# A change to a kernel

A Trainium2 kernel in raw Bass. Each change is traced through the code before it is run; then its result is given, and at the end why.

## The inputs

From the reference program:

~~~python
D_MODEL = 1024
BATCH = 1
SEQ = 512
DEPTH = 1
MIX_WIDTH = D_MODEL
SSM_WIDTH = MIX_WIDTH // 2
SSM_GROUP = 16
SSM_GROUPS = SSM_WIDTH // SSM_GROUP
SSM_STATE = 64
ATTN_WIDTH = MIX_WIDTH - SSM_WIDTH
HEAD_DIM = 64
N_Q_HEADS = ATTN_WIDTH // HEAD_DIM
N_KV_HEADS = 2
Q_PER_KV = N_Q_HEADS // N_KV_HEADS
KV_WIDTH = N_KV_HEADS * HEAD_DIM
IN_WIDTH = SSM_WIDTH + ATTN_WIDTH + 2 * KV_WIDTH
WINDOW = 128
BLOCK = 128
ROPE_DIM = HEAD_DIM // 4
ROPE_THETA = 500000.0
D_FF = -(-8 * D_MODEL // (3 * 256)) * 256
NORM_EPS = 1e-6
DT_MIN = 1e-3
DT_MAX = 1e-1
MASK_VALUE = -1e30
DEPTH_2 = 2
N_MIXERS = 2
N_ATTN_LAYERS = (DEPTH_2 + 1) // 2
N_HGRN_LAYERS = DEPTH_2 // 2
ATTN_HEAD_DIM = 64
ATTN_HEADS = D_MODEL // ATTN_HEAD_DIM
DILATED_PATTERNS = ((128, 1), (512, 4), (2048, 16))
N_GROUPS = len(DILATED_PATTERNS)
ROPE_THETA_2 = 10000.0
HGRN_EXPAND = 128
HGRN_HEADS = D_MODEL // HGRN_EXPAND
HGRN_DK = HGRN_EXPAND
HGRN_DV = D_MODEL // HGRN_HEADS
HGRN_CHUNK = 64
def setup_inputs(seed=0):
    out = dict(first_inputs(seed))
    for name, value in second_inputs(seed + 1).items():
        if name != "x":
            out[name + "_2"] = value
    return out
def setup_inputs(seed=0):
    import zlib
    import numpy as np
    out = dict(_drawn_inputs(seed))
    spreads = {}
    factors = {'ssm_lambda_re': 200.0,
     'b_glu': 5.164,
     'attn_sinks': 7.005,
     'hgrn_norm_g_2': 67.866,
     'lb_logits_2': 8.0,
     'ssm_lambda_im': 35.104,
     'ssm_log_dt': 40.856,
     'ssm_b_re': 48.376,
     'ssm_b_im': 48.768,
     'ssm_c_re': 48.768,
     'ssm_c_im': 48.928}
    for name, (base, spread) in spreads.items():
        noise = np.random.default_rng([zlib.crc32(name.encode()), seed]).standard_normal(out[name].shape)
        drawn = base * np.exp(spread * noise) if base else spread * noise
        out[name] = __import__('jax').numpy.asarray(drawn.astype(out[name].dtype))
    for name, factor in factors.items():
        out[name] = (out[name] * factor).astype(out[name].dtype)
    return out
~~~

## The kernel

This version passes the check below. Parts that the changes do not touch are left out, as marked.

~~~python
from contextlib import ExitStack
import numpy as np
import concourse.bass as bass
from concourse import mybir
P = 128
T = 512
D = 1024
DC = D // P
TB = T // P
CLASSES = 4
assert CLASSES == TB
HALF = 512
# ... lines 13 to 20 left out
HEAD_PAIRS = 8
GROUPS = 3
PAIR_TILES = 3 * GROUPS
CHUNK = 64
HG_HEADS = 8
SLAB = 2048
# ... lines 27 to 39 left out
        self.name, self.slab0, self.tile0, self.slabs = name, slab0, tile0, slabs
# ... lines 41 to 43 left out
        self.before = before
        self.cum = [0]
# ... lines 46 to 66 left out
STAGES = plan()
# ... lines 68 to 72 left out
def build(nc, w, x_in, gains_in, lam_in, sink_in, bc_in, c_in, pos_in, iota_in, const_in, freq_in, mask_in, rope2_in,
# ... lines 74 to 78 left out
    KB = 1024
    RAW_AT = base
    WH_AT = RAW_AT + 16 * KB
    WL_AT = WH_AT + 16 * KB
    XH_AT = WL_AT + 16 * KB
    XL_AT = XH_AT + 16 * KB
    H_AT = XL_AT + 16 * KB
    Y_AT = H_AT + 16 * KB
    BIG_AT = Y_AT + 16 * KB
# ... lines 88 to 97 left out
    raw = at("raw", RAW_AT, [2, SLAB])
    w_hi = at("w_hi", WH_AT, [2, SLAB], f32r)
    w_lo = at("w_lo", WL_AT, [2, SLAB], f32r)
    x_hi = at("x_hi", XH_AT, [DC, T], f32r)
    x_lo = at("x_lo", XL_AT, [DC, T], f32r)
# ... lines 103 to 137 left out
    o_class = at("o_class", BIG_AT + 58 * KB, [2, 2, CLASSES, 66])
# ... lines 139 to 189 left out
    o_far = at("o_far", where["root"], [2, TB, 66])
# ... lines 191 to 205 left out
    def chunk(buf, c):
        if isinstance(c, int):
# ... lines 208 to 215 left out
    NTH_SPREAD = {name: k for k, name in enumerate(SPREAD)}
# ... lines 217 to 223 left out
    XB = counts([("w_in", 8), ("w_glu", 4), ("w_out", 8), ("gate_up", 8), ("attn_in", 8), ("attn_out", 8),
                 ("up_a", 8), ("hgrn_in", 8), ("hgrn_out", 8), ("up_h", 8)])
# ... lines 226 to 236 left out
    SK = {name: k for k, (name, _) in enumerate(SUMS)}
# ... lines 238 to 240 left out
    ACC = {name: k for k, (name, _) in enumerate(ACCS)}
    MEANS = {name: k for k, (name, _) in enumerate(ACCS[2:])}
    PR = {name: k for k, name in enumerate(
        ["lr", "dt", "z", "k", "f", "e", "two_k", "em1", "mag", "th", "r", "r_turn", "r_hi", "r_lo", "sin", "sin_half",
         "c1", "am1", "ai", "den", "nr", "ni", "fr", "fi", "t0", "t1", "mag2", "mag4"])}
    def sem(name):
# ... lines 247 to 252 stand in the diff
    xhi_ready = sem("xhi_ready")
    xlo_ready = sem("xlo_ready")
    y_ready = sem("y_ready")
    merge_ready = sem("merge_ready")
# ... lines 257 to 308 left out
    vtok_ready = sem("vtok_ready")
    s2_done, max2_ready, p2_ready = sem("s2_done"), sem("max2_ready"), sem("p2_ready")
    s2_seen = sem("s2_seen")
    p2t_done = sem("p2t_done")
    p2t_ready = sem("p2t_ready")
    far_ready = sem("far_ready")
    mix_half, mix_exp = sem("mix_half"), sem("mix_exp")
    sums_sent = sem("sums_sent")
    joined = sem("joined")
    o2_done, o2_ready = sem("o2_done"), sem("o2_ready")
    o2t_done = sem("o2t_done")
    rope2_ready = sem("rope2_ready")
    hm_ready = sem("hm_ready")
    lb_half, lb_exp = sem("lb_half"), sem("lb_exp")
    dec_ready = sem("dec_ready")
    a_done, a_ready = sem("a_done"), sem("a_ready")
    ht_done, ht_ready = sem("ht_done"), sem("ht_ready")
    kv_done, st_ready = sem("kv_done"), sem("st_ready")
    oh_done, oh_ready = sem("oh_done"), sem("oh_ready")
    out_done = sem("out_done")
# ... lines 329 to 335 stand in the diff
                    (1, 5), (1, 6), (1, 7))
    W_IN_BANKS = (0, 1, 4, 5)
    TURN_FROM = 4
    GLU_BANKS = (0, 1, 2, 1)
    BLOCKS1 = [(b, min(b, 1) + 1) for b in range(TB)]
# ... lines 341 to 345 left out
    def joins(p, j):
        return j == 3 and not (isinstance(p, int) and p == 1)
    def widest(st):
        return max(st.body) * st.kc * P
    def next_width(st, c):
        own = c < len(st.body) - 1 or st.trips > 1
        after = [s for s in STAGES.values() if s.before is st] if c == len(st.body) - 1 else []
        return max([widest(st)] * own + [widest(s) for s in after])
    def first(i):
        return isinstance(i, int) and i == 0
    def four_banks(st, t):
        return ((st.tile0 % 2, (st.tile0 + 1) % 2, 2, 3))[t % 4]
    def pair_bank(st, p, sub, j):
        return four_banks(st, j) if first(p) else (st.tile0 + 9 * sub + j) % 2
    def bank_of(st, t):
        return four_banks(st, t) if st.name in PAIRED + OUT_PAIRED else (st.tile0 + t) % 2
    def read_before(before, st, t):
        return max((u + 1 for u in range(before.tiles) if bank_of(before, u) == bank_of(st, t)), default=0)
    def run(eng, st, body):
        if st.trips == 1:
            body(0, False)
        elif st is LAST:
# ... lines 368 to 373 left out
    with nc.Block() as block:
        @block.sync
        def _(sp):
            def load_x():
                for half in range(2):
                    sp.dma_start(x_raw[:, 4 * half:4 * half + 4, :], x_in[:, 4 * half:4 * half + 4, :]) \
                      .then_inc(x_ready[half], 16)
            for name, st in STAGES.items():
                def load(i, last, st=st, src=w[name]):
                    for c, tiles in enumerate(st.body):
                        n = st.slab0 + c + len(st.body) * i
                        slot, width = (st.slab0 + c) % 2, tiles * st.kc * P
                        if st.slab0 + c >= 2:
                            sp.wait_ge(wlo_ready, n - 1)
                        row = c + len(st.body) * i
                        part = src[row, :, 0:width] if isinstance(row, int) else \
                            src[ds(row, 1), :, 0:width].rearrange("a p n -> p (a n)")
                        sp.dma_start(raw[:, slot, 0:width], part).then_inc(raw_ready[slot], 16)
                        if st.slab0 + c == 0:
                            load_x()
                with_loop = st.trips > 1
                if with_loop:
                    with sp.Fori(0, st.trips) as i:
                        load(i, False)
                else:
                    load(0, False)
            for c in range(DC):
                sp.wait_ge(result_ready, c + 1)
                sp.dma_start(out[:, c, :], h[:, c, :]).then_inc(out_done, 16)
            sp.wait_ge(out_done, 16 * DC)
        @block.gpsimd
        def _(pool):
            for pads in (ab_re, ab_neg, ca_re, ca_im):
                last = pool.memset(pads[:, :, :, :], 0.0)
# ... lines 408 to 410 left out
            def accumulate(name, event):
                for c in range(DC - 1):
                    pool.wait_ge(y_ready, YB[event] + c + 1)
                    last = pool.tensor_tensor(acc_sq if c else acc, y[:, c, :], y[:, c, :], ALU.mult)
                    if c:
                        pool.drain()
                        last = pool.tensor_tensor(acc, acc, acc_sq, ALU.add)
                    if c < DC - 2:
# ... lines 419 to 430 stand in the diff
            send(0, 0)
            with pool.Fori(0, HEAD_PAIRS // 2 - 1) as i:
                send(2 * i + 1, 1)
                send(2 * i + 2, 0)
            send(HEAD_PAIRS - 1, 1)
        @block.tensor
        def _(pe):
            def slab(st, c, i, xs=None):
                slot, per = (st.slab0 + c) % 2, st.cum[-1]
                pe.wait_ge(wlo_ready, st.slab0 + c + 1 + len(st.body) * i)
                hi, lo = xs or (x_hi, x_lo)
                for m in range(st.body[c]):
                    t = st.cum[c] + m
                    if st.name in PAIRED:
                        pe.wait_ge(tile_free[st.reader], st.free0 + t - 3 + per * i)
                    elif first(i) and t < 2:
                        bank_read(st, t)
                    elif st.free0 + t >= 2:
                        pe.wait_ge(tile_free[st.reader], st.free0 + t - 1 + per * i)
                    o = ps[:, bank_of(st, t), :]
                    for k in range(st.kc):
                        a = (m * st.kc + k) * P
                        pe.matmul(o, w_lo[:, slot, a:a + P], hi[:, k, :], start=k == 0, stop=False)
                        pe.matmul(o, w_hi[:, slot, a:a + P], lo[:, k, :], start=False, stop=False)
                        last = pe.matmul(o, w_hi[:, slot, a:a + P], hi[:, k, :], start=False, stop=k == st.kc - 1)
                    last.then_inc(tile_done, 1)
# ... lines 457 to 464 left out
            def first_slab(st, xs, ready, before, beside=None, chunks=None):
                slot, chunks = st.slab0 % 2, chunks or range(st.kc)
                if 0 in chunks:
                    pe.wait_ge(wlo_ready, st.slab0 + 1)
                hi, lo = xs or (x_hi, x_lo)
                for k in chunks:
# ... lines 471 to 477 stand in the diff
                        pe.matmul(o, w_hi[:, slot, a:a + P], lo[:, k, :], start=False, stop=False)
                        last = pe.matmul(o, w_hi[:, slot, a:a + P], hi[:, k, :], start=False, stop=last_one)
                        if last_one:
                            last.then_inc(tile_done, 1)
                    if beside:
                        beside(k)
            def first_pair(st, ready, before, beside=None):
                pe.wait_ge(wlo_ready, st.slab0 + 1)
                for c, k in PAIR_ORDER:
                    slot = (st.slab0 + c) % 2
                    if c == 0:
                        pe.wait_ge(ready, before + k + 1)
                    elif k == 0:
                        pe.wait_ge(wlo_ready, st.slab0 + 2)
                    for m in range(2):
# ... lines 493 to 495 left out
                        pe.matmul(o, w_lo[:, slot, a:a + P], x_hi[:, k, :], start=k == 0, stop=False)
                        pe.matmul(o, w_hi[:, slot, a:a + P], x_lo[:, k, :], start=False, stop=False)
                        last = pe.matmul(o, w_hi[:, slot, a:a + P], x_hi[:, k, :], start=False, stop=k == DC - 1)
                        if k == DC - 1:
                            last.then_inc(tile_done, 1)
                    if beside:
                        beside(c, k)
            def out_chunk(st, xs, c, k):
                slot = (st.slab0 + c) % 2
                pe.wait_ge(xlo_ready, XB[st.name] + k + 1)
                if k == 0:
                    pe.wait_ge(wlo_ready, st.slab0 + c + 1)
                hi, lo = xs
                for m in range(2):
                    if (c, k) == (0, 0):
                        pe.wait_ge(tile_free[st.reader], st.free0 + m - 1)
                    o, a = ps[:, bank_of(st, 2 * c + m), :], (m * DC + k) * P
                    pe.matmul(o, w_lo[:, slot, a:a + P], hi[:, k, :], start=k == 0, stop=False)
                    pe.matmul(o, w_hi[:, slot, a:a + P], lo[:, k, :], start=False, stop=False)
                    last = pe.matmul(o, w_hi[:, slot, a:a + P], hi[:, k, :], start=False, stop=k == DC - 1)
                    if k == DC - 1:
                        last.then_inc(tile_done, 1)
            def dense(name, operand=None, xs=None, hid=None, beside=None, begun=0):
                st = STAGES[name]
                if name in PAIRED:
                    read_out(st.before, st)
                    first_pair(st, xlo_ready, XB[operand], beside)
# ... lines 523 to 596 left out
            def w_in_slab(c):
                slot = (st.slab0 + c) % 2
                pe.wait_ge(wlo_ready, st.slab0 + c + 1)
                for m in range(2):
# ... lines 601 to 613 left out
                    last.then_inc(tile_done, 1)
# ... lines 615 to 647 left out
            pe.wait_ge(tile_free["dve"], STAGES["w_in"].tiles - 2)
# ... lines 649 to 672 left out
            with pe.Fori(0, 2) as i:
# ... lines 674 to 696 left out
                def glu_part(s):
                    m = s // 2
                    slot = (glu_st.slab0 + m // 2) % 2
                    if s == 0:
                        pe.wait_ge(xlo_ready, XB["w_glu"] + glu_st.kc)
                    if s % 4 == 0:
                        pe.wait_ge(wlo_ready, glu_st.slab0 + m // 2 + 1 + 2 * i)
# ... lines 704 to 711 left out
                    if s % 2:
                        last.then_inc(tile_done, 1)
# ... lines 714 to 761 left out
            def scores2(pa, old, b):
                near = NEAR2[b]
                if b == 0:
                    pe.wait_ge(rot_ready, 6 * pa + 6)
# ... lines 766 to 775 left out
            def turn2(pa, b):
                pe.wait_ge(p2_ready, TB * pa + b + 1)
                if not (isinstance(pa, int) and pa == 0 and b == 0):
                    pe.wait_ge(p2t_ready, 2 * TB * pa + 2 * b)
# ... lines 780 to 783 left out
            def values2(pa, old, b):
                near = NEAR2[b]
                if b == 0:
                    pe.wait_ge(vtok_ready, 3 * pa + 3)
                pe.wait_ge(p2t_ready, 2 * TB * pa + 2 * b + 2)
                if not (isinstance(pa, int) and pa == 0 and b == 0):
                    pe.wait_ge(o2_ready, TB * pa + b)
                for hh in range(2):
                    value = slice(64 * hh, 64 * hh + 64)
# ... lines 793 to 800 left out
            def turn_value(p, sub, t):
                pe.wait_ge(tile_free["act"], st.free0 + PAIR_TILES * p + t + 1)
                if not (isinstance(p, int) and p == 0 and t == 2):
# ... lines 804 to 807 left out
            def attention(p, sub, i, project, attend):
                old, pa = 1 - sub, p - 1
                for j in range(10):
                    if attend:
                        if j in (2, 4, 6, 8):
                            turn2(pa, j // 2 - 1)
                        if j in (1, 3, 5, 7):
                            scores2(pa, old, j // 2)
                        if j in (3, 5, 7, 9):
                            values2(pa, old, (j - 3) // 2)
                        if j == 1:
                            turn_value(pa, old, 8)
                    if project and j in (4, 7) and not first(p):
                        turn_value(p, sub, j - 2)
                    if project and j <= 8 and not (first(p) and j < 4):
                        project_tile(p, sub, i, j)
                    elif first(p) and j == 0:
                        first_pair(st, xlo_ready, XB["attn_in"])
                    if first(p) and j in (4, 7):
                        turn_value(p, sub, j - 2)
                    if not project and 2 <= j <= DC:
                        turn_output(j - 2, 7)
                    if not project and 3 <= j <= DC + 1:
# ... lines 831 to 837 stand in the diff
                elif c < DC - 1:
                    pe.wait_ge(xlo_ready, XB["attn_out"] + c)
                pe.wait_ge(joined, c + 1)
                for b in range(TB):
                    last = pe.transpose(ps[:, bank, b * P:(b + 1) * P], o2_tok[:, b, c * P:(c + 1) * P], ident)
                last.then_inc(o2t_done, 1)
            def project_tile(p, sub, i, j):
                c = 5 * sub + j // 2
                slot, m = (st.slab0 + c) % 2, j % 2
                if m == 0:
                    pe.wait_ge(wlo_ready, st.slab0 + 5 * p + j // 2 + 1)
                pe.wait_ge(tile_free["act"], st.free0 + 9 * p + j - (3 if first(p) else 1))
                o = ps[:, pair_bank(st, p, sub, j), :]
                for k in range(DC):
                    a = (m * DC + k) * P
                    pe.matmul(o, w_lo[:, slot, a:a + P], x_hi[:, k, :], start=k == 0, stop=False)
                    pe.matmul(o, w_hi[:, slot, a:a + P], x_lo[:, k, :], start=False, stop=False)
                    last = pe.matmul(o, w_hi[:, slot, a:a + P], x_hi[:, k, :], start=False, stop=k == DC - 1)
                last.then_inc(tile_done, 1)
            read_out(st.before, st)
            attention(0, 0, 0, True, False)
            attention(1, 1, 0, True, True)
            with pe.Fori(0, HEAD_PAIRS // 2 - 1) as i:
# ... lines 861 to 867 stand in the diff
                paired = name in OUT_PAIRED
                if not paired and (operand or hid is not None):
                    first_slab(st, xs, hid_ready if hid is not None else xlo_ready,
                               hid if hid is not None else XB[operand], None, range(begun, st.kc))
                hi, lo = xs or (x_hi, x_lo)
                shift_point = (4, 2) if paired else shift_at(st)
# ... lines 874 to 880 stand in the diff
                    else:
                        pe.wait_ge(tile_free[st.reader], st.free0 + t - (3 if paired else 1))
                    o = ps[:, bank_of(st, t), :]
                    for k in range(st.kc):
                        if (t, k) == shift_point:
# ... lines 886 to 894 left out
                        pe.matmul(o, w_lo[:, slot, a:a + P], hi[:, k, :], start=k == 0, stop=False, skip_group_check=True)
                        pe.matmul(o, w_hi[:, slot, a:a + P], lo[:, k, :], start=False, stop=False, skip_group_check=True)
                        last = pe.matmul(o, w_hi[:, slot, a:a + P], hi[:, k, :], start=False, stop=k == st.kc - 1,
                                         skip_group_check=True)
                    last.then_inc(tile_done, 1)
# ... lines 900 to 907 left out
            def norm_and_ffn(layer, proj, up, down):
                dense_normed(proj, "mix", layer, operand=proj, begun=DC - 1, xs=(xo_hi, xo_lo) if layer == "h" else None)
# ... lines 910 to 913 left out
            norm_and_ffn("a", "attn_out", "up_a", "down_a")
            st = STAGES["hgrn_in"]
            O_BANK = SUM
            def hgrn_tile(hd, par, j, chunks):
                c, m = 2 * par + j // 2, j % 2
                slot, o = (st.slab0 + c) % 2, ps[:, (st.tile0 + 3 * par + j) % 2, :]
                if 0 in chunks:
                    if m == 0:
                        pe.wait_ge(wlo_ready, st.slab0 + 2 * hd + j // 2 + 1)
                    pe.wait_ge(tile_free["act"], st.free0 + 3 * hd + j - 1)
                for k in chunks:
                    a = (m * DC + k) * P
                    pe.matmul(o, w_lo[:, slot, a:a + P], x_hi[:, k, :], start=k == 0, stop=False)
                    pe.matmul(o, w_hi[:, slot, a:a + P], x_lo[:, k, :], start=False, stop=False)
                    last = pe.matmul(o, w_hi[:, slot, a:a + P], x_hi[:, k, :], start=False, stop=k == DC - 1)
                if DC - 1 in chunks:
                    last.then_inc(tile_done, 1)
            def step(hd, par, project, attend):
# ... lines 932 to 955 left out
                if attend:
                    pe.wait_ge(ht_ready, a + 1)
                    pe.wait_ge(root_ready, SK["head0"] + a)
                    for c in range(7):
                        half = slice(CHUNK * (c % 2), CHUNK * (c % 2) + CHUNK)
# ... lines 961 to 991 left out
            def first_triple():
                pe.wait_ge(wlo_ready, st.slab0 + 1)
                for c, k in TRIPLE_ORDER:
                    slot = (st.slab0 + c) % 2
                    if c == 0:
                        pe.wait_ge(xlo_ready, XB["hgrn_in"] + k + 1)
                    elif k == 0:
                        pe.wait_ge(wlo_ready, st.slab0 + 2)
                    for j in (0, 1) if c == 0 else (2,):
# ... lines 1001 to 1006 left out
                        if k == DC - 1:
                            last.then_inc(tile_done, 1)
# ... lines 1009 to 1022 left out
        def _(act):
# ... lines 1024 to 1032 left out
            def split_hi(st, c, i, unready=False):
                n0 = st.slab0 + c + 1
                slot, trip = n0 % 2, len(st.body)
                act.wait_ge(raw_ready[slot], 16 * (n0 // 2 + 1 + (trip // 2) * i))
                if n0 >= 2:
                    act.wait_ge(tile_done, st.tile0 + st.cum[c] + st.cum[-1] * i)
                width = next_width(st, c)
                act.activation(w_hi[:, slot, 0:width], raw[:, slot, 0:width], ACT.Copy).then_inc(whi_ready, 1)
            def part_hi(event, c, src, scale=1.0):
                act.activation(chunk(x_hi, c), src, ACT.Copy, scale=scale).then_inc(xhi_ready, 1)
# ... lines 1043 to 1054 left out
            act.wait_ge(raw_ready[0], 16)
            act.activation(w_hi[:, 0, :], raw[:, 0, :], ACT.Copy).then_inc(whi_ready, 1)
# ... lines 1057 to 1079 left out
            act.activation(ident_b[:, :], ident, ACT.Copy).then_inc(mask_ready, 1)
# ... lines 1081 to 1085 left out
            for j in range(STEP):
                for n, sign in enumerate((1.0, -1.0)):
                    act.wait_ge(lw_done, 2 * j + n + 1)
                    act.activation(lw[:, n, STEP - 1 - j, :, :].rearrange("p a c -> p (a c)"), ps[:, 2 + n, :],
                                   ACT.Copy, scale=sign).then_inc(lw_ready, 1)
# ... lines 1091 to 1097 left out
            for i in range(4):
                act.wait_ge(pre_gelu, i + 1)
                if i >= 2:
                    act.wait_ge(xlo_ready, XB["w_glu"] + i - 1)
# ... lines 1102 to 1105 left out
            act.activation(v1_tok[:, :, :].rearrange("p a c -> p (a c)"), ps[:, 2, :], ACT.Copy).then_inc(vt1_ready, 1)
            st = STAGES["w_glu"]
            def gate(c, i):
                act.wait_ge(tile_done, st.tile0 + 2 * c + 2 + 4 * i)
# ... lines 1110 to 1171 left out
            act.activation(root[0:1, :], ps[0:1, SUM, :], ACT.Copy).then_inc(row_ready, 1)
# ... lines 1173 to 1175 left out
            for n in range(2):
                def gated(st, c, i, n=n):
# ... lines 1178 to 1181 left out
                    if n:
                        act.wait_ge(tile_done, st.tile0)
                    act.activation(chunk(hid_hi, k), tmp[:, 3, :], ACT.Copy).then_inc(hid_half, 1)
# ... lines 1185 to 1196 left out
            def attention(p, sub, i, project, attend):
                old, pa = 1 - sub, p - 1
                for j in range(10):
                    if first(p) and j == 0:
                        split_hi(st, 1, 0)
                    if project and j <= 8 and j % 2 == 0 and not (first(p) and j <= 2):
                        c = 5 * sub + j // 2
                        n0 = st.slab0 + c + 1
                        act.wait_ge(raw_ready[n0 % 2], 16 * (n0 // 2 + 1 + 5 * i))
                        act.wait_ge(tile_done, st.tile0 + 9 * p + j)
                        act.activation(w_hi[:, n0 % 2, :], raw[:, n0 % 2, :], ACT.Copy).then_inc(whi_ready, 1)
                    if attend and j == 1:
                        value_out(pa, old, 8)
                    if project and j in (4, 7):
                        value_out(p, sub, j - 2)
                    if not project and j == 0:
                        split_hi(STAGES["attn_out"], 0, 0)
                    if attend and joins(p, j):
                        mix_weights(pa)
                    if attend and j in (1, 3, 5, 7):
                        b = j // 2
                        near = NEAR2[b]
                        act.wait_ge(max2_ready, TB * pa + b + 1)
                        for hh in range(2):
# ... lines 1221 to 1223 left out
                            last = act.activation(p2[:, hh, near * P:(near + 2) * P], ps[:, 2 + hh, 2 * P:4 * P], ACT.Exp,
                                                  bias=o_class[:, old, hh, b, 64:65], scale=0.125,
                                                  accum_out=o_class[:, old, hh, b, 65:66])
# ... lines 1227 to 1229 left out
                    if project and j <= 8:
                        act.wait_ge(tile_done, st.tile0 + 9 * p + j + 1)
# ... lines 1232 to 1234 left out
                        last = act.activation(tile, bank, ACT.Copy)
                        if j % 3 != 2:
                            n = 2 * (j // 3) + j % 3
                            if not (isinstance(p, int) and p == 0 and n < 2):
                                act.wait_ge(rot_ready, 6 * p + n - 1)
                            turned = in_classes(swapped[:, n % 2, :]) if j >= 3 else swapped[:, n % 2, :]
                            for a in range(4):
                                to, at_ = 32 * a, 32 * (a ^ 1)
                                last = act.activation(turned[to:to + 32], bank[at_:at_ + 32], ACT.Copy)
                        last.then_inc(tile_free["act"], 1)
                if not project:
                    mix_weights(HEAD_PAIRS)
            def value_out(p, sub, t):
                act.wait_ge(vt2_done, 3 * p + t // 3 + 1)
                act.activation(v_tok[:, sub, t // 3, :, :].rearrange("p a c -> p (a c)"), ps[:, 7, :],
                               ACT.Copy).then_inc(vtok_ready, 1)
            def mix_weights(nth):
                act.wait_ge(mix_half, nth)
                both = mix[:, 1:3, :].rearrange("p a b -> p (a b)")
                act.activation(both, both, ACT.Exp).then_inc(mix_exp, 1)
            def output_hi(c, bank):
                act.wait_ge(o2t_done, c + 1)
                part_hi("attn_out", c, ps[:, bank, :])
            attention(0, 0, 0, True, False)
            attention(1, 1, 0, True, True)
            with act.Fori(0, HEAD_PAIRS // 2 - 1) as i:
                attention(2 * i + 2, 0, i + 1, True, True)
                attention(2 * i + 3, 1, i + 1, True, True)
            attention(HEAD_PAIRS, 0, 0, False, True)
            output_hi(DC - 1, 5)
            def hidden(key):
                def body(st, c, i):
                    for m in range(2):
                        t = 2 * c + m
                        k = t + 4 * i
                        act.wait_ge(tile_done, st.tile0 + t + 4 * i + 1)
                        act.wait_ge(hid_ready, HB[key] + k - 1)
                        act.activation(tmp[:, t % 2, :], ps[:, bank_of(st, t), :], ACT.Relu).then_inc(tile_free["act"], 1)
                        act.drain()
                        act.activation(chunk(hid_hi, k), tmp[:, t % 2, :], ACT.Square).then_inc(hid_half, 1)
                return body
# ... lines 1276 to 1285 stand in the diff
            def normed_out(name, layer, part):
                st, var, out = STAGES[name], f"var_{part}_{layer}", YB[f"out_{part}_{layer}"]
                nth = MEANS[f"mean_{part}_{layer}"]
                shift, _ = shift_at(st)
                def body(c, i):
                    for m in range(st.body[c]):
                        t = st.cum[c] + m + st.cum[-1] * i
                        if t == shift:
                            act.wait_ge(acc_summed, nth + 1)
                            act.activation(root[:, :], ps[:, SUM, :], ACT.Copy, scale=1.0 / P).then_inc(root_ready, 1)
# ... lines 1296 to 1302 left out
            def normed(layer, part, n, after):
                for c in range(DC):
# ... lines 1305 to 1307 left out
                    if after:
                        act.activation(x_hi[:, c, :], y[:, c, :], ACT.Identity, scale=g, bias=b).then_inc(xhi_ready, 1)
                    else:
                        last.then_inc(result_ready, 1)
            def norm_and_ffn(layer, proj, up, down, n, after):
                normed_out(proj, layer, "mix")
                split_hi(STAGES[f"{up}0"], 0, 0)
# ... lines 1315 to 1322 left out
            def split_next(hd, par, i, n):
                st = STAGES["hgrn_in"]
                c = 2 * par + n + 1
                slot, width = (st.slab0 + c) % 2, SLAB // 2 if n == 0 else SLAB
                act.wait_ge(raw_ready[slot], 16 * ((st.slab0 + c) // 2 + 1 + 2 * i))
                act.wait_ge(tile_done, st.tile0 + 3 * hd + 2 * n)
                act.activation(w_hi[:, slot, 0:width], raw[:, slot, 0:width], ACT.Copy).then_inc(whi_ready, 1)
            act.wait_ge(rot_ready, 6 * HEAD_PAIRS)
            for n, dst in enumerate((a_mask, run_mask, start_mask)):
# ... lines 1332 to 1337 left out
            def step(hd, par, i, project, attend):
                a = hd - 1
                banks = [ps[:, four_banks(st, j) if first(hd) else (st.tile0 + 3 * par + j) % 2, :] for j in range(3)]
                if project:
                    split_next(hd, par, i, 1 if first(hd) else 0)
                    act.wait_ge(tile_done, st.tile0 + 3 * hd + 1)
# ... lines 1344 to 1353 left out
                if project:
                    act.wait_ge(tile_done, st.tile0 + 3 * hd + 2)
# ... lines 1356 to 1362 left out
                if project:
                    act.wait_ge(tile_done, st.tile0 + 3 * hd + 3)
                    act.activation(hg_v[:, par, :], banks[2], ACT.Copy).then_inc(tile_free["act"], 1)
# ... lines 1366 to 1370 left out
            def head_hi(hd):
                act.wait_ge(oh_ready, hd + 1)
                act.activation(chunk(xo_hi, hd), chunk(hg_o, hd), ACT.Copy).then_inc(xhi_ready, 1)
# ... lines 1374 to 1384 left out
        def _(dve):
            tt, ts, stt, settle = dve.tensor_tensor, dve.tensor_scalar, dve.scalar_tensor_tensor, dve.drain
            def split_lo(st, c, i):
                n0 = st.slab0 + c + 1
                slot = n0 % 2
                dve.wait_ge(whi_ready, n0 + 1 + len(st.body) * i)
                width = next_width(st, c)
                tt(w_lo[:, slot, 0:width], raw[:, slot, 0:width], w_hi[:, slot, 0:width].bitcast(f32), ALU.subtract) \
                    .then_inc(wlo_ready, 1)
            def second_lo(name, half):
                n0 = STAGES[name].slab0 + 1
                slot = n0 % 2
                cols = slice(SLAB // 2 * half, SLAB // 2 * half + SLAB // 2)
                dve.wait_ge(whi_ready, n0 + 1)
                last = tt(w_lo[:, slot, cols], raw[:, slot, cols], w_hi[:, slot, cols].bitcast(f32), ALU.subtract)
                if half == 1 or name == "hgrn_in":
                    last.then_inc(wlo_ready, 1)
            def part_lo(event, c, src):
                dve.wait_ge(xhi_ready, XB[event] + c + 1)
                tt(chunk(x_lo, c), src, chunk(x_hi, c).bitcast(f32), ALU.subtract).then_inc(xlo_ready, 1)
            def part_lo_gain(event, c, src, scale):
                dve.wait_ge(xhi_ready, XB[event] + c + 1)
                stt(x_lo[:, c, :], src, scale, x_hi[:, c, :].bitcast(f32), ALU.mult, ALU.subtract).then_inc(xlo_ready, 1)
# ... lines 1408 to 1418 left out
            dve.wait_ge(whi_ready, 1)
            tt(w_lo[:, 0, :], raw[:, 0, :], w_hi[:, 0, :].bitcast(f32), ALU.subtract).then_inc(wlo_ready, 1)
# ... lines 1421 to 1547 left out
            def input_matrix():
# ... lines 1549 to 1553 left out
                for g in range(2):
                    rows, cols = slice(64 * g, 64 * g + 64), slice(16 * g, 16 * g + 16)
# ... lines 1556 to 1558 left out
                dve.sem_inc(ab_ready, 1)
            def output_matrix():
# ... lines 1561 to 1566 left out
                for g in range(2):
                    rows, cols = slice(64 * g, 64 * g + 64), slice(16 * g, 16 * g + 16)
# ... lines 1569 to 1572 left out
                for g in range(2):
                    rows, cols = slice(64 * g, 64 * g + 64), slice(16 * g, 16 * g + 16)
                    tt(ca_im[rows, :, :, cols], ca_part[0][rows], ca_part[2][rows], ALU.add)
                settle()
                dve.sem_inc(ca_ready, 1)
# ... lines 1578 to 1596 left out
            def take(t):
                dve.wait_ge(tile_done, t + 1)
# ... lines 1599 to 1625 left out
            def ssm_chunk(c):
                dve.wait_ge(yssm_done, c + 1)
                if c >= 2:
                    dve.wait_ge(xlo_ready, XB["w_glu"] + c - 1)
# ... lines 1630 to 1655 left out
            def demodulate(bt):
# ... lines 1657 to 1668 left out
                dve.sem_inc(v_ready, 1)
# ... lines 1670 to 1687 left out
            def glu(c, i):
# ... lines 1689 to 1692 left out
                dve.sem_inc(y_ready, 1)
            with dve.Fori(0, 2) as i:
# ... lines 1695 to 1700 left out
                def maximum1(s):
# ... lines 1702 to 1711 left out
                    tt(st_[:, 6:8], sinks, st_[:, 2:4], ALU.subtract).then_inc(max1_ready, 1)
# ... lines 1713 to 1769 left out
            def tiles(put):
                def body(st, c, i):
                    for m in range(st.body[c]):
                        t = st.cum[c] + m
                        dve.wait_ge(tile_done, st.tile0 + t + st.cum[-1] * i + 1)
# ... lines 1775 to 1778 left out
            def keep_and_tell(t, bank):
                ts(chunk(y, t), bank, 1.0, None, ALU.mult).then_inc(tile_free["dve"], 1)
                settle()
                dve.sem_inc(y_ready, 1)
            def add_and_tell(t, bank):
                tt(chunk(y, t), bank, chunk(y, t), ALU.add).then_inc(tile_free["dve"], 1)
                settle()
                dve.sem_inc(y_ready, 1)
            def residual(t, bank):
                stt(chunk(y, t), chunk(h, t), ALPHA, bank, ALU.mult, ALU.add).then_inc(tile_free["dve"], 1)
            def residual_and_tell(t, bank):
                residual(t, bank)
                settle()
                dve.sem_inc(y_ready, 1)
# ... lines 1793 to 1813 left out
            split_lo(STAGES["gate_up0"], 1, 0)
            keep_rstd("pre_ffn")
            for n in range(2):
                def gated(st, c, i, n=n):
                    k = c + 2 * i
                    for m in range(2):
                        t = 2 * c + m
                        dve.wait_ge(tile_done, st.tile0 + t + 4 * i + 1)
# ... lines 1822 to 1825 left out
                        if m == 0:
                            dve.sem_inc(gate_scaled, 1)
# ... lines 1828 to 1831 left out
                    tt(chunk(hid_lo, k), tmp[:, 3, :], chunk(hid_hi, k).bitcast(f32), ALU.subtract).then_inc(hid_ready, 1)
                rest(f"gate_up{n}", gated)
                rest(f"down{n}", tiles(keep if n == 0 else add_and_tell))
            post_norm("post_ffn", "g_post_ffn", attn_lo)
            st = STAGES["attn_in"]
            def join(pair, sub):
                def flat(buf):
                    return buf.rearrange("p h b -> p (h b)")
                dve.wait_ge(far_ready, 128 * pair + 128)
                far_max, far_sum = o_far[:, :, :, 64], o_far[:, :, :, 65]
                lows, mixed = mix[:, 0, :].rearrange("p (h b) -> p h b", h=2), mix[:, 2, :].rearrange("p (h b) -> p h b", h=2)
                totals = mix[:, 4, :].rearrange("p (h b) -> p h b", h=2)
                tt(lows, near_max[:, sub], far_max, ALU.min)
                settle()
                tt(mix[:, 1, :], mix[:, 0, :], flat(near_max[:, sub]), ALU.subtract)
                tt(mixed, lows, far_max, ALU.subtract).then_inc(mix_half, 1)
                dve.wait_ge(mix_exp, pair + 1)
# ... lines 1849 to 1859 left out
                far = o_far[:, :, :, 0:64].rearrange("p h b d -> p (h b) d")
# ... lines 1861 to 1863 left out
                for hh in range(2):
                    last = tt(o2_tok[:, :, ds(P * pair + 64 * hh, 64)], o_near[:, hh], o_far[:, hh, :, 0:64], ALU.add)
                last.then_inc(joined, 1)
                settle()
            def attention(p, sub, i, project, attend):
                old, pa = 1 - sub, p - 1
                for j in range(10):
                    if attend and j in (2, 4, 6, 8):
                        b = j // 2 - 1
                        width = (NEAR2[b] + 2) * P
                        for hh in range(2):
                            dve.wait_ge(p2t_done, 2 * TB * pa + 2 * b + hh + 1)
                            dve.tensor_copy(p2_t[:, hh, 0:width], ps[:, 5 + hh, 0:width]).then_inc(p2t_ready, 1)
                    if attend and j in (1, 3, 5, 7):
# ... lines 1878 to 1880 left out
                        dve.wait_ge(s2_done, TB * pa + b + 1)
                        dve.sem_inc(s2_seen, 1)
# ... lines 1883 to 1889 left out
                        ts(o_class[:, old, :, b, 64], st_[:, 2:4], -0.125, None, ALU.mult).then_inc(max2_ready, 1)
# ... lines 1891 to 1894 left out
                    if attend and j in (3, 5, 7, 9):
                        b = (j - 3) // 2
                        dve.wait_ge(o2_done, TB * pa + b + 1)
                        both = ps[:, 4, 0:256].rearrange("p (h k d) -> p h k d", h=2, k=2)
                        dve.tensor_copy(o_near[:, :, b, :], both[:, :, 0, :])
                        dve.tensor_copy(o_class[:, old, :, b, 0:64], both[:, :, 1, :]).then_inc(o2_ready, 1)
# ... lines 1901 to 1904 left out
                    if project and j <= 8 and j % 2 == 0 and not (first(p) and j <= 2):
                        c = 5 * sub + j // 2
                        n0 = st.slab0 + c + 1
                        dve.wait_ge(whi_ready, st.slab0 + 5 * p + j // 2 + 2)
                        tt(w_lo[:, n0 % 2, :], raw[:, n0 % 2, :], w_hi[:, n0 % 2, :].bitcast(f32), ALU.subtract) \
                            .then_inc(wlo_ready, 1)
# ... lines 1911 to 1931 left out
            def hidden(key):
                def body(st, c, i):
                    for m in range(2):
# ... lines 1935 to 1939 left out
                        tt(chunk(hid_lo, k), tmp[:, 2 + t % 2, :], chunk(hid_hi, k).bitcast(f32), ALU.subtract) \
                            .then_inc(hid_ready, 1)
                return body
            def normed_out(name, layer, part):
                st, var, nth = STAGES[name], f"var_{part}_{layer}", MEANS[f"mean_{part}_{layer}"]
                shift, _ = shift_at(st)
                def shifted(c):
                    if part == "mix":
                        stt(y[:, c, :], h[:, c, :], ALPHA, root[:, :], ALU.mult, ALU.subtract)
                    else:
                        tt(y[:, c, :], y[:, c, :], root[:, :], ALU.subtract)
# ... lines 1951 to 1957 left out
                def body(c, i):
                    for m in range(st.body[c]):
                        t = st.cum[c] + m + st.cum[-1] * i
                        bank = ps[:, bank_of(st, t), :]
                        dve.wait_ge(tile_done, st.tile0 + t + 1)
# ... lines 1963 to 1967 left out
                        dve.sem_inc(y_ready, 1)
                        if t == shift - 1:
                            dve.wait_ge(root_ready, SK[f"mean_{part}_{layer}"] + 1)
                            for d in range(shift):
                                tt(y[:, d, :], y[:, d, :], root[:, :], ALU.subtract)
# ... lines 1973 to 1977 left out
                                fold(d)
                        if shift <= t < DC - 1:
                            fold(t)
                        if t == DC - 2:
# ... lines 1982 to 1991 stand in the diff
            def layer_norm(layer, part, n, after):
                name, var, nth = f"mean_{part}_{layer}", f"var_{part}_{layer}", MEANS[f"mean_{part}_{layer}"]
                mean, scale = ps[:, SPREAD_MEAN, :], ps[:, SPREAD[var], :]
                dve.wait_ge(mean_ready, nth + 1)
# ... lines 1996 to 2000 left out
                stt(var4, ps[:, SUM, 0:TB], 1.0 / D, var4, ALU.mult, ALU.subtract).then_inc(var4_ready, 1)
# ... lines 2002 to 2004 left out
                for c in range(2):
                    tt(y[:, c, :], y[:, c, :], mean, ALU.subtract)
                settle()
                dve.wait_ge(rstd_spread, NTH_SPREAD[var] + 1)
                for c in range(DC):
                    tt(y[:, c, :], y[:, c, :], scale, ALU.mult).then_inc(y_ready, 1)
                    if c + 2 < DC:
                        tt(y[:, c + 2, :], y[:, c + 2, :], mean, ALU.subtract)
# ... lines 2013 to 2032 left out
            tt(lbp[:, 2, :], l0, lbp[:, 4, :], ALU.subtract)
            tt(lbp[:, 3, :], l1, lbp[:, 4, :], ALU.subtract).then_inc(lb_half, 1)
# ... lines 2035 to 2045 left out
            def split_next(hd, par, n):
                slot, width = (st.slab0 + 2 * par + n + 1) % 2, SLAB // 2 if n == 0 else SLAB
                dve.wait_ge(whi_ready, st.slab0 + 2 * hd + n + 2)
                tt(w_lo[:, slot, 0:width], raw[:, slot, 0:width], w_hi[:, slot, 0:width].bitcast(f32), ALU.subtract) \
                    .then_inc(wlo_ready, 1)
            def head_lo(hd):
                dve.wait_ge(xhi_ready, XB["hgrn_out"] + hd + 1)
                tt(chunk(xo_lo, hd), chunk(hg_o, hd), chunk(xo_hi, hd).bitcast(f32), ALU.subtract).then_inc(xlo_ready, 1)
# ... lines 2054 to 2152 left out
def layout(a):
# ... lines 2154 to 2164 left out
    first = 0
# ... lines 2166 to 2222 left out
~~~

## The check

Each version is built for the chip and then run in the instruction-level simulator with its race detector on. The run must end, and the outputs must be finite and agree with the reference within bounds. A version can fail by a data race, a semaphore race, a deadlock, NaN or inf, wrong values, a read of memory that it has not written, or a refusal by the build. The simulator fills memory that was never written with NaN and refuses most reads of bytes that still belong to an earlier tile.

## Change 1, to the kernel above

~~~diff
--- before.py
+++ after.py
@@ -247,6 +247,7 @@
         return nc.alloc_semaphore(name)
     raw_ready = [sem("raw_ready0"), sem("raw_ready1")]
     whi_ready = sem("whi_ready")
+    half_hi, half_lo = sem("half_hi"), sem("half_lo")
     wlo_ready = sem("wlo_ready")
     tile_done = sem("tile_done")
     tile_free = {e: sem("tile_free_" + e) for e in ("dve", "act")}
@@ -329,7 +330,7 @@
     LAST = STAGES["down_h1"]
     SMALL = 9
     PAIRED = ("gate_up0", "up_a0", "up_h0")
-    OUT_PAIRED = ("hgrn_out", )
+    OUT_PAIRED = ("attn_out", "hgrn_out")
     PAIR_ORDER = ((0, 0), (0, 1), (1, 0), (1, 1), (0, 2), (0, 3), (0, 4), (1, 2), (0, 5), (0, 6), (1, 3), (0, 7), (1, 4),
                   (1, 5), (1, 6), (1, 7))
     TRIPLE_ORDER = ((0, 0), (0, 1), (1, 0), (0, 2), (1, 1), (0, 3), (1, 2), (0, 4), (1, 3), (0, 5), (0, 6), (1, 4), (0, 7),
@@ -419,12 +420,12 @@
                         pool.drain()
                 last.then_inc(acc_ready, 1)
             def send(pa, old):
-                pool.wait_ge(o2_ready, TB * pa + TB)
                 if not (isinstance(pa, int) and pa == 0):
                     pool.wait_ge(joined, pa)
-                pool.sem_inc(sums_sent, 1)
-                for hh in range(2):
-                    for b in range(TB):
+                for b in range(TB):
+                    pool.wait_ge(o2_ready, TB * pa + b + 1)
+                    pool.sem_inc(sums_sent, 1)
+                    for hh in range(2):
                         pool.dma_start(o_far[:, hh, b, :], o_class[32 * b:32 * b + 32, old, hh, :, :]).then_inc(far_ready, 16)
             for name, event in ACCS[:2]:
                 accumulate(name, event)
@@ -471,7 +472,7 @@
                     first, last_one = k == 0, k == st.kc - 1
                     pe.wait_ge(ready, before + k + 1)
                     for m in range(st.body[0]):
-                        if first and st.name != "attn_out":
+                        if first:
                             bank_read(st, m)
                         o, a = ps[:, (st.tile0 + m) % 2, :], (m * st.kc + k) * P
                         pe.matmul(o, w_lo[:, slot, a:a + P], hi[:, k, :], start=first, stop=False)
@@ -831,7 +832,7 @@
                         out = STAGES["attn_out"]
                         if j == 3:
                             read_out(out.before, out)
-                        first_slab(out, None, xlo_ready, XB["attn_out"], chunks=range(j - 3, j - 2))
+                        out_chunk(out, (x_hi, x_lo), 0, j - 3)
             def turn_output(c, bank):
                 if c == 0:
                     pe.wait_ge(vtok_ready, 3 * HEAD_PAIRS)
@@ -861,7 +862,11 @@
                 attention(2 * i + 2, 0, i + 1, True, True)
                 attention(2 * i + 3, 1, i + 1, True, True)
             attention(HEAD_PAIRS, 0, 0, False, True)
+            for k in range(DC - 1):
+                out_chunk(STAGES["attn_out"], (x_hi, x_lo), 1, k)
             turn_output(DC - 1, 5)
+            for c in range(2):
+                out_chunk(STAGES["attn_out"], (x_hi, x_lo), c, DC - 1)
             def dense_normed(name, part, layer, xs=None, hid=None, operand=None, begun=0):
                 st, mean, var = STAGES[name], f"mean_{part}_{layer}", f"var_{part}_{layer}"
                 out, nth = YB[f"out_{part}_{layer}"], MEANS[mean]
@@ -874,7 +879,9 @@
                 for t in range(4 if paired else st.body[0], DC):
                     c, m = divmod(t, st.body[0])
                     slot = (st.slab0 + c) % 2
-                    if m == 0:
+                    if paired and t == 4:
+                        pe.wait_ge(half_lo, OUT_PAIRED.index(name) + 1)
+                    elif m == 0 or paired and t == 5:
                         pe.wait_ge(wlo_ready, st.slab0 + c + 1)
                     if t < 2:
                         bank_read(st, t)
@@ -1276,10 +1283,15 @@
             def flat_trips(st, body):
                 paired = st.name in OUT_PAIRED
                 if paired:
-                    split_hi(st, 1, 0)
+                    slot = st.slab0 % 2
+                    act.wait_ge(raw_ready[slot], 16 * (st.slab0 // 2 + 2))
+                    act.wait_ge(tile_done, st.tile0 + st.cum[1])
+                    for half, done in enumerate((half_hi, whi_ready)):
+                        cols = slice(SLAB // 2 * half, SLAB // 2 * half + SLAB // 2)
+                        act.activation(w_hi[:, slot, cols], raw[:, slot, cols], ACT.Copy).then_inc(done, 1)
                 for i in range(st.trips):
                     for c in range(len(st.body)):
-                        begun = i == 0 and (paired or st.name == "attn_out" and c == 0)
+                        begun = i == 0 and paired
                         if not (st is LAST and i == st.trips - 1 and c == len(st.body) - 1) and not begun:
                             split_hi(st, c, i)
                         body(c, i)
@@ -1982,10 +1994,16 @@
                             dve.sem_inc(folded, 1)
                 paired = st.name in OUT_PAIRED
                 if paired:
-                    split_lo(st, 1, 0)
+                    slot, first_half, second_half = st.slab0 % 2, slice(0, SLAB // 2), slice(SLAB // 2, SLAB)
+                    dve.wait_ge(half_hi, OUT_PAIRED.index(st.name) + 1)
+                    tt(w_lo[:, slot, first_half], raw[:, slot, first_half], w_hi[:, slot, first_half].bitcast(f32),
+                       ALU.subtract).then_inc(half_lo, 1)
+                    dve.wait_ge(whi_ready, st.slab0 + 3)
+                    tt(w_lo[:, slot, second_half], raw[:, slot, second_half], w_hi[:, slot, second_half].bitcast(f32),
+                       ALU.subtract).then_inc(wlo_ready, 1)
                 for i in range(st.trips):
                     for c in range(len(st.body)):
-                        begun = i == 0 and (paired or st.name == "attn_out" and c == 0)
+                        begun = i == 0 and paired
                         if not (st is LAST and i == st.trips - 1 and c == len(st.body) - 1) and not begun:
                             split_lo(st, c, i)
                         body(c, i)
~~~

### Trace

1. Diff, in order.
 - New semaphores `half_hi` and `half_lo`.
 - `OUT_PAIRED` gains `attn_out`, so its tiles use `four_banks` (two low banks, 2, 3).
 - `send`: the `o2_ready` wait, `sums_sent` and the two `hh` DMAs move inside a loop over b.
 - `first_slab`: the `attn_out` exception goes.
 - In the last `attention` call, `out_chunk` for c=0 replaces `first_slab`. After it come c=1 chunks 0..6, `turn_output(7)`, then chunk 7 of both.
 - `dense_normed`: t=4 waits `half_lo`, t=5 waits `wlo_ready`.
 - ACT and DVE split the third slab in two halves, and `begun` becomes `i == 0 and paired`.

2. Half split, counts. `OUT_PAIRED.index` gives 0 for `attn_out` and 1 for `hgrn_out`, so the waits are 1 and 2, in program order. ACT increments `half_hi` once and `whi_ready` once per stage. DVE increments `half_lo` once and `wlo_ready` once. The old `split_hi(st, 1, 0)` and `split_lo(st, 1, 0)` also gave one each, so later counts hold. `16 * (st.slab0 // 2 + 2)` equals `16 * (n0 // 2 + 1)` for n0 = slab0+2.

3. Half split, columns. For t=4, m=0 and k=0..7, `a` runs 0..896, so bytes are taken from columns 0..1023, the first half. For t=5, m=1, `a` runs 1024..1920, the second half, behind `wlo_ready` at slab0+3. Can ACT overwrite `w_hi` while slab 0 is still being multiplied? It waits `tile_done` at tile0+cum[1] = tile0+2, which comes after `out_chunk(..., 0, 7)`. Both slab-0 tiles are finished by then.

4. `begun`. With two-slab bodies and two trips, i=0 needs splits of slabs 1 and 2. Slab 1's hi comes from `split_hi(STAGES["attn_out"], 0, 0)` inside ACT's `attention`, and slab 2 from the halves. i=1, c=0 splits slab 3 behind tile0+4. The DVE line that splits slab 1's lo is left out.

5. Banks of `out_chunk`. c=0 goes to the low banks, with `read_out` at j=3 before it. c=1 goes to banks 2 and 3, which held the scores. Are those still being read? `turn2(7, 3)` at j=8 waits `p2_ready` at 32, and ACT's `Exp` reads follow DVE's `max2_ready`. The increment of `p2_ready` is on a left-out line, but its count is per block. Nothing printed leaves bank 2 or 3 in use. For t=4 the PE waits `tile_free` at free0+1, so tile 0's bank has been read.

6. Order around `turn_output(7)`. `out_chunk(1, k)` for k=0..6 needs `xlo_ready` up to XB+7, given by chunks turned at j=2..8. Chunk 7 of both slabs follows the turn, and waits XB+8. ACT's `output_hi(DC - 1, 5)` precedes `flat_trips`, so the printed waits form no cycle.

7. `send`, counts. Eight DMAs of 16 still make 128 per pair, matching `dve.wait_ge(far_ready, 128 * pair + 128)`. `joined` at pa still protects `o_far` from overwriting before `join(pa-1)` has read it. `sums_sent` now rises four times per pair; any waiter for it is on left-out lines, so nothing rests on that.

8. `send`, source bytes. `o_class` is `[2, 2, CLASSES, 66]` per partition: buffer, head, class slot, 66 values. DVE writes for block b:
 `dve.tensor_copy(o_class[:, old, :, b, 0:64], both[:, :, 1, :]).then_inc(o2_ready, 1)`.
 So block b fills slot b on all 128 partitions. DVE also writes `[..., b, 64]`, and ACT writes `[..., b, 65]` by `accum_out`.
 The DMA reads `o_class[32 * b:32 * b + 32, old, hh, :, :]`: 32 partitions and all four slots. The b of the DMA is a partition group, while the b of the writer is a slot. Does one `o2_ready` step cover the bytes that one DMA reads?

9. First trip, pa=0. The new wait for b=0 is `o2_ready >= 1`. Slot 0 is then written. The DMA reads partitions 0..31, slots 0, 1, 2, 3. Slots 1, 2 and 3 get their 64 values at DVE's j=5, 7 and 9, bringing `o2_ready` to 2, 3 and 4. For b=1 the wait is 2 and slots 2, 3 are missing; for b=2 it is 3 and slot 3 is missing. Only b=3, with the wait at 4, has all slots. The old code waited `TB * pa + TB` = 4 before any DMA, which was the line that ordered these accesses.

10. Does another wait hold the DMA back? For pa=0 the `joined` wait is skipped. For a middle pair, pa=3, `joined >= 3` says that `join(2)` is over, and that happens near j=3 of the step that attends pair 3, before slots 1..3 of pair 3 get their values. `sem_inc` waits on nothing. `far_ready` is waited on only later, by `join`. In the other direction, DVE's writes of slots 1..3 wait on `o2_done` from the PE, a chain that passes through `p2t_ready`, `p2_ready` and `max2_ready` and never through these DMAs' completion. So the DMA read and the DVE write of `o_class[0:32, 0, :, 1:4, 0:64]` are unordered. The Trainium skill's DMA page gives completion semaphores as the order a kernel author has; none stands here.

11. Last trip, pa=7: the wait for b=0 is 29 while the read needs 32, the same shortfall. The stale or missing slots would enter `o_far`, and through `join` the output. On pair 0 the slots may also never have been written under this name; whether older data lies in those bytes depends on left-out layout lines.

12. Ranking. The halves, banks and `out_chunk` order close on printed lines apart from the noted omissions. The `send` hunk leaves three of every four DMA groups reading slots that DVE and ACT are yet to write, with no wait in either direction, on every pair. The forecast is a data race on `o_class`, first at pair 0, group b=0. A never-written read or wrong values could only follow from that same missing order.

Verdict before the run: it fails with a data race (chance of passing: 4 in 100).

### Result

The version failed with a data race.

~~~text
RaceCondition: Single-core race (core 0)
READ(o_class_89) without proper synchronization with prior op WRITE(o_class_89) which is Activation instruction #320, but this READ is only synchronized with Activation instructions through #317. The current op is SDMA packets on SWDGE queue 0 (qPoolDynamic) engines 0,1,2,3,4,5,6,7,8,9,10,11,12,13,14,15 (#0 on engine 0).
Prior Instruction I-8607 : ACT Activation out=[dt.float32@p2_86_set+256:[[1024, 128], [1, 256]], dt.float32@o_class_89_set+131:[[1056, 128], [1, 1]]] in=[dt.float32@ps_set+1280:[[4096, 128], [1, 256]], dt.float32@o_class_89_set+130:[[1056, 128], [1, 1]], 0.125, 0] func=ActivationFunctionType.Exp 
Current Instruction I-835 :  PL DMACopy out=[dt.float32@o_far_139_set:[[528, 128], [1, 1], [1, 66]]] in=[dt.float32@o_class_89_set:[[1056, 32], [66, 4], [1, 66]]] queue=qPoolDynamic mode=Copy oob_is_err=True cce_op=AluOpType.bypass single_packet=False ant_dge_precooked=False  update:S[far_ready]+=16
  Fi
~~~

## Trying a fix

Steps 8 to 10 found it. Activation #320 writes offset 131 = 66 + 65, slot 1's sum; the `[66, 4]` DMA read, ordered through #317, spans four slots. Every group needs `TB * pa + TB`; one `sums_sent` per pair restores the count that unchanged waiters likely expect.

~~~diff
--- before.py
+++ after.py
@@ -423,7 +423,7 @@
                 if not (isinstance(pa, int) and pa == 0):
                     pool.wait_ge(joined, pa)
+                pool.wait_ge(o2_ready, TB * pa + TB)
+                pool.sem_inc(sums_sent, 1)
                 for b in range(TB):
-                    pool.wait_ge(o2_ready, TB * pa + b + 1)
-                    pool.sem_inc(sums_sent, 1)
                     for hh in range(2):
                         pool.dma_start(o_far[:, hh, b, :], o_class[32 * b:32 * b + 32, old, hh, :, :]).then_inc(far_ready, 16)
~~~

The fourth `o2_ready` step follows all four blocks' writes, so each DMA reads finished slots. `far_ready` still gains 128 per pair and `sums_sent` again gains one, as before the change. The swapped issue order touches disjoint `o_far` blocks. The remaining risk is a second fault hidden by the early race: banks 2 and 3 or the half splits, now used by `attn_out`. Their printed waits close, so passing is likely. Chance of passing: 83 in 100.

The patched version passed the check.

The pass confirms that waiting for all four blocks closes the race, and it is a cure: each DMA now follows the writes it reads. It gives up sending per block, keeping only that hunk's issue order; the `attn_out` work stays. Restoring both lines at once proves nothing about `sums_sent`, whose waiters the try guessed at from left-out lines. The patched version was not run on a chip.

## Why change 1 failed

The rule comes from the code: a DMA that reads 32 partitions across all class slots may start only when every block has filled its slot, since a block fills one slot on all partitions. Before the change, `pool.wait_ge(o2_ready, TB * pa + TB)` ahead of all the pair's DMAs protected these lines.

A chip would be harmed too: the engines run independently, so the DMA can copy slots that are not yet filled (not run).

The trace in hindsight. Steps 8 and 9 decided it, and they hold. Step 10 named DVE's write of elements 0 to 63, whereas the message names ACT's `accum_out`; step 8 had listed that write and step 12 included ACT, and the missing order is the same. The result agrees with step 12's first place as far as buffer 0 and group 0; the message does not name the pair.

The patched version passed with the halves, banks and `out_chunk` order unchanged, so no second fault showed behind the race, as step 12 expected of those parts. Still unread, being on left-out lines, are DVE's split of slab 1 (step 4) and the `p2_ready` increments (step 5); step 4's two slabs and two trips also rest on an unprinted plan.

To carry over. When a wait for a whole group is split into one wait per item, check that the index means the same axis for writer and reader: here each DMA took a partition group across every slot, so it needed all the blocks.
